# A change to a kernel

A Trainium2 kernel in Tile. Each change is traced through the code before it is run; then its result is given, and at the end why.

## The inputs

From the reference program:

~~~python
D_MODEL = 1024
BATCH = 1
SEQ = 2048
DEPTH = 1
MIX_WIDTH = D_MODEL
HGRN_WIDTH = MIX_WIDTH // 2
HGRN_HEADS = 4
HGRN_HEAD_DIM = HGRN_WIDTH // HGRN_HEADS
GLA_VAL = MIX_WIDTH - HGRN_WIDTH
GLA_HEADS = 4
GLA_KEY = GLA_VAL // 2
GLA_DK = GLA_KEY // GLA_HEADS
GLA_DV = GLA_VAL // GLA_HEADS
GLA_RANK = 16
GLA_GATE_NORM = 16.0
IN_SIZES = (HGRN_WIDTH, HGRN_WIDTH, HGRN_WIDTH, HGRN_WIDTH,
            GLA_KEY, GLA_KEY, GLA_VAL, GLA_VAL, GLA_RANK)
IN_DIM = sum(IN_SIZES)
CHUNK = 64
D_FF = 2816
CONV_W = 3
N_MOD = 6
EPS = 1e-6
kernel_name = "hybrid_hgrn2_gla_convffn_adaln"
_first_inputs = setup_inputs
_narrow_inputs = setup_inputs
_drawn_inputs = setup_inputs
def setup_inputs(seed: int = 0) -> dict:
    key = jax.random.key(seed)
    ks = jax.random.split(key, 20)
    f32 = jnp.float32
    nrm = lambda k, shape, s: jax.random.normal(k, shape, f32) * s
    L, D = DEPTH, D_MODEL
    return {
        "x": nrm(ks[0], (BATCH, SEQ, D), 1.0),
        "c": nrm(ks[1], (BATCH, D), 1.0),
        "ln1_g": 1.0 + nrm(ks[2], (L, D), 0.02),
        "ln2_g": 1.0 + nrm(ks[3], (L, D), 0.02),
        "w_ada": nrm(ks[4], (L, D, N_MOD * D), 0.5 * D ** -0.5),
        "b_ada": nrm(ks[5], (L, N_MOD * D), 0.01),
        "w_in": nrm(ks[6], (L, D, IN_DIM), D ** -0.5),
        "lb_params": nrm(ks[7], (L, HGRN_WIDTH), 0.1),
        "w_gk": nrm(ks[8], (L, GLA_RANK, GLA_KEY), GLA_RANK ** -0.5),
        "b_gk": nrm(ks[9], (L, GLA_KEY), 0.01),
        "gn_a": 1.0 + nrm(ks[10], (L, HGRN_HEAD_DIM), 0.02),
        "gn_b": 1.0 + nrm(ks[11], (L, GLA_DV), 0.02),
        "w_out": nrm(ks[12], (L, MIX_WIDTH, D), MIX_WIDTH ** -0.5),
        "w_up": nrm(ks[13], (L, D, 2 * D_FF), D ** -0.5),
        "conv_w": nrm(ks[14], (L, CONV_W, 2 * D_FF), CONV_W ** -0.5),
        "conv_b": nrm(ks[15], (L, 2 * D_FF), 0.01),
        "w_down": nrm(ks[16], (L, D_FF, D), D_FF ** -0.5),
        "lnf_g": 1.0 + nrm(ks[17], (D,), 0.02),
    }
def setup_inputs(seed=0):
    import zlib
    import numpy as np
    out = dict(_first_inputs(seed))
    spreads = {}
    factors = {}
    for name, (base, spread) in spreads.items():
        noise = np.random.default_rng([zlib.crc32(name.encode()), seed]).standard_normal(out[name].shape)
        drawn = base * np.exp(spread * noise) if base else spread * noise
        out[name] = __import__('jax').numpy.asarray(drawn.astype(out[name].dtype))
    for name, factor in factors.items():
        out[name] = (out[name] * factor).astype(out[name].dtype)
    return out
def setup_inputs(seed=0):
    out = dict(_narrow_inputs(seed))
    wider = {'ln1_g': 7.15,
     'ln2_g': 11.0,
     'b_ada': 5.18,
     'b_gk': 12.0,
     'gn_a': 12.0,
     'gn_b': 12.0,
     'conv_b': 12.0,
     'lnf_g': 3.23}
    for name, times in wider.items():
        mean = out[name].mean()
        out[name] = (mean + times * (out[name] - mean)).astype(out[name].dtype)
    return out
def setup_inputs(seed=0):
    import zlib
    import numpy as np
    out = dict(_drawn_inputs(seed))
    spreads = {}
    factors = {'b_gk': 6.178}
    for name, (base, spread) in spreads.items():
        noise = np.random.default_rng([zlib.crc32(name.encode()), seed]).standard_normal(out[name].shape)
        drawn = base * np.exp(spread * noise) if base else spread * noise
        out[name] = __import__('jax').numpy.asarray(drawn.astype(out[name].dtype))
    for name, factor in factors.items():
        out[name] = (out[name] * factor).astype(out[name].dtype)
    return out
~~~

## The kernel

This version passes the check below. Parts that the changes do not touch are left out, as marked.

~~~python
from collections import defaultdict
from contextlib import ExitStack
import concourse.bass as bass
import concourse.tile as tile
from concourse import mybir
from concourse.masks import make_identity
from concourse._compat import with_exitstack
F32 = mybir.dt.float32
F32R = mybir.dt.float32r
U8 = mybir.dt.uint8
AF = mybir.ActivationFunctionType
ALU = mybir.AluOpType
AX = mybir.AxisListType
ENG = mybir.EngineType
P = 128
S = 2048
D = 1024
KD = D // P
# ... lines 19 to 23 left out
CH = 64
HC = CH // 2
# ... lines 26 to 33 left out
FILL = 5
DOWN_ORDER = list(range(FILL, NF)) + list(range(FILL))
# ... lines 36 to 38 left out
def in_names():
    n = [f"f{h}" for h in range(4)]
    n += ["q0"] + [f"ia{i}" for i in range(4)] + ["q1", "q2", "q3"]
    n += ["kb0", "qb0", "kb1", "qb1"]
# ... lines 43 to 45 left out
def weight_names():
    n = in_names()
    n += [f"o{j}" for j in range(KD)]
    for f in range(NF):
        n += [f"ua{f}", f"uv{f}"]
    return n
@with_exitstack
def kernel_body(
# ... lines 54 to 65 left out
    wt: bass.AP,
# ... lines 67 to 77 left out
):
    nc = tc.nc
    act, vec, pool, pe, sp = nc.scalar, nc.vector, nc.gpsimd, nc.tensor, nc.sync
    WIDX = {n: i for i, n in enumerate(weight_names())}
    lead = ctx.enter_context(tc.tile_pool(name="lead", bufs=1))
    slots = ctx.enter_context(tc.tile_pool(name="slots", bufs=61))
    wsp = ctx.enter_context(tc.tile_pool(name="wsp", bufs=4))
    bigp = ctx.enter_context(tc.tile_pool(name="bigp", bufs=12))
# ... lines 86 to 92 left out
    def slot(dt=F32):
        return slots.tile([P, T], dt, tag="s", name="s")
    def big(dt=F32):
        return bigp.tile([P, BBUF], dt, tag="big", name="big")
# ... lines 97 to 108 left out
    def split_into(hi, lo, src, hi_engine=None, lo_engine=None):
        if hi_engine is None:
            act.copy(hi, src)
        else:
            hi_engine.tensor_copy(hi, src)
        (lo_engine or vec).tensor_tensor(lo, src, hi.bitcast(F32), op=ALU.subtract)
# ... lines 115 to 118 left out
    c_sb = cons([P, KD], "c_sb")
    g1_sb = cons([P, KD], "g1_sb")
    g2_sb = cons([P, KD], "g2_sb")
    lb_sb = cons([P, 4], "lb_sb")
    omlb = cons([P, 4], "omlb")
    wgk_sb = cons([3 * RK, 256], "wgk_sb", F32R)
    bgk_sb = cons([P, 2], "bgk_sb")
    gna_sb = cons([P, P], "gna_sb")
    gnb_sb = cons([P, P], "gnb_sb")
    cw_sb = cons([P, 2 * NF, 3], "cw_sb")
    cb_sb = cons([P, 2 * NF], "cb_sb")
    ones = cons([P, P], "ones")
    ones_r = cons([P, P], "ones_r", F32R)
    resets = cons([P, T], "resets")
    mask = cons([P, P], "mask", U8)
    maskf = slots.tile([P, P], F32, tag="s", name="maskf")
    halo = cons([P, 2 * NF, 2], "halo")
    St = [cons([P, P], f"St{i}") for i in range(6)]
    gain = [cons([P, KD], f"gain{i}") for i in range(2)]
    shift2 = cons([P, KD], "shift2")
    gt = [cons([P, KD], f"gt{i}") for i in range(2)]
    lnf_sb = cons([P, KD], "lnf_sb")
    b1_sb = cons([P, KD, 2], "b1_sb")
    m1_sb = cons([P, KD, 2], "m1_sb")
    sp.dma_start(c_sb, c)
    make_identity(nc, ident)
    pool.memset(ones, 1.0)
    pool.memset(resets, 1.0)
    pool.memset(resets.rearrange("p (c t) -> p c t", t=CH)[:, :, 0:1], 0.0)
    pool.memset(maskf, 1.0)
    pool.affine_select(
        out=maskf,
        in_=maskf,
        compare_op=ALU.is_ge,
        fill=0.0,
        base=0,
        pattern=[[1, P]],
        channel_multiplier=-1,
    )
    vec.tensor_copy(mask, maskf)
    pool.memset(halo, 0.0)
    for t_ in St:
        pool.memset(t_, 0.0)
    def load_rest():
        pool.tensor_copy(ones_r, ones)
        sp.dma_start(g2_sb, g2)
        sp.dma_start(lb_sb, lbp)
        gk_raw = slot()[0 : 3 * RK, 0:256]
        sp.dma_start(gk_raw, wgk)
        act.copy(wgk_sb, gk_raw)
        lo = slice(2 * RK, 3 * RK)
        vec.tensor_tensor(wgk_sb[lo], gk_raw[lo], wgk_sb[lo].bitcast(F32), op=ALU.subtract)
        sp.dma_start(bgk_sb, bgk)
        sp.dma_start(gna_sb, gna)
        sp.dma_start(gnb_sb, gnb)
        sp.dma_start(cw_sb.rearrange("p a b -> p (a b)"), cw)
        sp.dma_start(cb_sb, cb)
        sp.dma_start(lnf_sb, lnf)
        mx, e_, sm = tiny(4, "lba"), tiny(4, "lbb"), tiny(4, "lbc")
        vec.tensor_tensor(mx, lb_sb, lb_sb, op=ALU.max)
        vec.tensor_tensor(mx, lb_sb, mx, op=ALU.subtract)
        act.activation(e_, mx, AF.Exp)
        vec.reciprocal(sm, e_)
# ... lines 182 to 187 stand in the diff
        for hh in range(2):
            acc = slot()
            pool.memset(acc, 0.0)
            sp.dma_start(acc[0:1, :], b_ada[j - 2 : j - 1, hh * T : (hh + 1) * T])
            ada_acc[j].append(acc)
    ada_raw = {}
    def ada_load(j, k):
        ada_raw[j, k] = []
        for hh in range(2):
            raw = slot()
            sp.dma_start(raw, w_ada[k * P : (k + 1) * P, (j - 2) * D + hh * T : (j - 2) * D + (hh + 1) * T])
            ada_raw[j, k].append(raw)
    def ada_tile(j, k):
        for acc, raw in zip(ada_acc[j], ada_raw.pop((j, k))):
            vec.scalar_tensor_tensor(acc, raw, c_sb[:, k : k + 1], acc, op0=ALU.mult, op1=ALU.add)
    def ada_columns(j, ks):
        acc = ada_acc[j]
        pt = bank()
        for k in ks:
            pe.matmul(
                pt[:, k : k + 1], lhsT=acc[k // 4][:, (k % 4) * P : (k % 4 + 1) * P], rhs=ones[:, 0:1], start=True, stop=True
            )
        return pt[:, ks[0] : ks[-1] + 1], slice(ks[0], ks[-1] + 1)
    def ada_norm2(j, ks):
        pt, kc = ada_columns(j, ks)
        if j == 4:
            vec.scalar_tensor_tensor(gain[1][:, kc], pt, 1.0, g2_sb[:, kc], op0=ALU.add, op1=ALU.mult)
        else:
            vec.tensor_copy({2: gt[0], 3: shift2, 5: gt[1]}[j][:, kc], pt)
    ada1_raw = {}
    def ada1_load(k):
        ada1_raw[k] = []
        for n in range(4):
            raw = slot()
            sp.dma_start(raw, w_ada1[k, n])
            ada1_raw[k].append(raw)
    ada1_acc = {}
    def ada1_sum(k, n):
        raw = ada1_raw[k][n]
        if n == 0:
            ada1_acc[k] = slot()
        for m in range(2):
            acc = ada1_acc[k][:, m * 2 * P : (m + 1) * 2 * P]
            src, cs = raw[:, m * 2 * P : (m + 1) * 2 * P], c_sb[:, 2 * n + m : 2 * n + m + 1]
            if n == 0:
                if k == 1:
                    vec.tensor_scalar(acc, src, cs, None, op0=ALU.mult)
                else:
                    act.mul(acc, src, cs)
            else:
                vec.scalar_tensor_tensor(acc, src, cs, acc, op0=ALU.mult, op1=ALU.add)
        if n == 3:
            del ada1_raw[k]
            acc = ada1_acc[k]
            vec.tensor_tensor(acc[:, 0 : 2 * P], acc[:, 0 : 2 * P], acc[:, 2 * P : T], op=ALU.add)
    def ada1_direct(k):
        pt = bank()
        for n, raw in enumerate(ada1_raw.pop(k)):
            for r in range(2):
                for m in range(2):
                    c0 = (2 * r + m) * P
                    i = 2 * n + r
                    pe.matmul(
                        pt[:, m : m + 1],
                        lhsT=raw[:, c0 : c0 + P],
                        rhs=c_sb[:, i : i + 1],
                        start=(i == 0 and m == 0),
                        stop=(i == KD - 1 and m == 1),
# ... lines 256 to 279 left out
        t_ = tiny(n, f"rt{n}")
        vec.tensor_tensor(t_, r, r, op=ALU.mult)
        vec.tensor_tensor(t_, t_, v, op=ALU.mult)
        vec.tensor_scalar(t_, t_, -0.5, 1.5, op0=ALU.mult, op1=ALU.add)
        vec.tensor_tensor(r, r, t_, op=ALU.mult)
# ... lines 285 to 298 left out
    def at(i, fn):
        side[i].append(fn)
# ... lines 301 to 309 left out
    def feature_mm(h, dst):
        def mm(w):
            pt = bank()
            n = 0
            for k in range(KD):
                if k == KD // 2:
                    run_half()
                for wv, hv in split_passes(w[0], h[k]):
                    pe.matmul(
                        pt, lhsT=wv[:, k * P : (k + 1) * P], rhs=hv, start=(n == 0), stop=(n == 3 * KD - 1)
# ... lines 320 to 323 left out
    def token_mm(lhs, i, n, banks):
        def mm(w):
            if i == 0:
                banks.extend(bank() for _ in range(NT))
            for tt in range(NT):
                for k2 in range(2):
                    k = 2 * i + k2
                    ps = split_passes(lhs[k], w[0])
                    for m, (hv, wv) in enumerate(ps):
# ... lines 333 to 352 left out
        hi, lo = slot(F32R), slot(F32R)
# ... lines 354 to 359 left out
    def norm1_load(s):
        xn1[s] = []
        for tt in range(NT):
            r0 = s * T + tt * P
            hv = []
            for hh in range(2):
                t_ = slot()
                sp.dma_start(t_, x[r0 : r0 + P, hh * T : (hh + 1) * T])
# ... lines 368 to 381 left out
    def norm1_loadT(s):
        xT[s] = []
        for k in range(KD):
# ... lines 385 to 399 left out
        hi, lo = slot(F32R)[:, 0:n], slot(F32R)[:, 0:n]
        split_into(hi, lo, acc)
        return hi, lo
    def rstd_row(parts):
        n_ = parts[0].shape[-1]
        pt = bank()[:, 0:n_]
        for n, part in enumerate(parts):
            pe.matmul(pt, lhsT=ones_r, rhs=part, start=(n == 0), stop=(n == 1))
        v, r, t_ = slot()[:, 0:n_], slot()[:, 0:n_], slot()[:, 0:n_]
# ... lines 409 to 411 left out
        vec.tensor_tensor(t_, r, r, op=ALU.mult)
        vec.scalar_tensor_tensor(t_, t_, -0.5, v, op0=ALU.mult, op1=ALU.mult)
        vec.scalar_tensor_tensor(r, t_, 1.5, r, op0=ALU.add, op1=ALU.mult)
# ... lines 415 to 418 left out
        for t_ in xT[s]:
# ... lines 420 to 426 left out
    def norm1_T(s, ks):
        for k in ks:
# ... lines 429 to 433 left out
            vec.scalar_tensor_tensor(lo, t_, shift, hi.bitcast(F32), op0=ALU.add, op1=ALU.subtract)
# ... lines 435 to 447 left out
    def resid_load(s):
        x1[s] = []
        for k in range(4):
            t_ = big()
# ... lines 452 to 456 left out
        t_ = x1_of(s, j)
        vec.scalar_tensor_tensor(t_, t_, gain[1][:, j : j + 1], rrow2[s], op0=ALU.mult, op1=ALU.mult)
        act.activation(t_, t_, AF.Identity, bias=shift2[:, j : j + 1])
        return t_
    def parts_of(src):
        hi, lo = slot(F32R), slot(F32R)
# ... lines 463 to 467 left out
    def c3(t_, n=CH):
        return t_.rearrange("p (c t) -> p c t", t=n)
    class Unit:
        def __init__(self, sc, qscale, st, heads):
            self.sc, self.qscale, self.st, self.heads = sc, qscale, st, heads
        def stage_a(self):
# ... lines 474 to 487 left out
            vec.tensor_tensor(
                c3(r), bv, bv[:, :, CH // 2 : CH // 2 + 1].broadcast_to([P, T // CH, CH]), op=ALU.subtract
            )
            pool.tensor_tensor(
                c3(l_), bv[:, :, CH - 1 : CH].broadcast_to([P, T // CH, CH]), bv, op=ALU.subtract
            )
            self.dl = tiny(T // CH, "dl")
            self.dp = tiny(NT, "dp")
            act.activation(self.dl.unsqueeze(2), bv[:, :, CH - 1 : CH], AF.Exp, scale=sc)
# ... lines 497 to 504 left out
        def stage_b(self):
            k4 = self.k.rearrange("p (n two t) -> p n two t", two=2, t=CH)
            l4 = self.e4.rearrange("p (n two t) -> p n two t", two=2, t=CH)
            dv = self.dl.rearrange("p (n two) -> p n two", two=2)
            kq = slot().rearrange("p (w n t) -> p w n t", w=2, t=CH)
            self.kx, self.qx = kq[:, 0], kq[:, 1]
            vec.tensor_tensor(self.e2, self.k, self.e2, op=ALU.mult)
            pool.tensor_tensor(self.kx, k4[:, :, 0], l4[:, :, 0], op=ALU.mult)
            pool.tensor_tensor(l4[:, :, 1], k4[:, :, 1], l4[:, :, 1], op=ALU.mult)
            pool.tensor_tensor(
                l4[:, :, 0], self.kx, dv[:, :, 1:2].broadcast_to([P, NT, CH]), op=ALU.mult
            )
            self.k = None
        def qmul(self, o_, q_, e_):
            if self.qscale == 1.0:
                vec.tensor_tensor(o_, q_, e_, op=ALU.mult)
            else:
                vec.scalar_tensor_tensor(o_, q_, self.qscale, e_, op0=ALU.mult, op1=ALU.mult)
        def stage_c(self):
            q = self.q
            q4 = q.rearrange("p (n two t) -> p n two t", two=2, t=CH)
            b4 = self.e3.rearrange("p (n two t) -> p n two t", two=2, t=CH)
            dv = self.dl.rearrange("p (n two) -> p n two", two=2)
            pt = bank()
            for p in range(NT):
                pe.transpose(pt[:, p * P : (p + 1) * P], self.e4[:, p * P : (p + 1) * P], ident)
            self.qmul(self.e1, q, self.e1)
            self.qmul(self.qx, q4[:, :, 1], b4[:, :, 1])
            self.qp = []
            for n, hd in enumerate(self.heads):
                rs = slice(hd["lo"], hd["hi"])
                last = n == len(self.heads) - 1
                qp = self.e3 if last else slot()
                if not last:
                    pool.memset(qp[hd["hi"] :], 0.0)
                o4 = qp.rearrange("p (n two t) -> p n two t", two=2, t=CH)
                self.qmul(o4[rs, :, 0], q4[rs, :, 0], b4[rs, :, 0])
                pool.tensor_tensor(
                    o4[rs, :, 1],
                    self.qx[rs],
                    dv[rs, :, 0:1].broadcast_to([hd["hi"] - hd["lo"], NT, CH]),
                    op=ALU.mult,
                )
                self.qp.append(qp)
                if last and hd["lo"]:
                    pool.memset(qp[: hd["lo"]], 0.0)
            self.kt = slot()
            act.copy(self.kt, pt)
            self.q = None
            self.e4 = None
        def stage_d(self):
            self.sct = []
            self.scores(self.heads[0])
        def scores(self, hd):
            kt_t, qt_t = self.e2, self.e1
            lo, hi, v, col = hd["lo"], hd["hi"], hd["v"], hd["col"]
            sb = bank()
            for p in range(NT):
                for r0 in range(0, P, HC):
                    c0, c1 = p * P + r0, p * P + (r0 // CH + 1) * CH
                    pe.matmul(
                        sb[r0 : r0 + HC, c0:c1],
                        lhsT=kt_t[lo:hi, c0 : c0 + HC],
                        rhs=qt_t[lo:hi, c0:c1],
                        start=True,
# ... lines 570 to 582 stand in the diff
            for c0 in range(0, P, HC):
                rs = slice(c0, c0 + HC)
                mk = mask[rs, c0:P].unsqueeze(1).broadcast_to([HC, NT, P - c0])
                vec.copy_predicated(sct[rs, :, c0:P], mk, sv[rs, :, c0:P])
            self.sct.append(sct)
        def stage_d2(self):
            for hd in self.heads[1:]:
                self.scores(hd)
            ub = bank()
            for p in range(NT):
                for hd in self.heads:
                    lo, hi, v, col = hd["lo"], hd["hi"], hd["v"], hd["col"]
                    pe.matmul(
                        ub[lo:hi, p * P : (p + 1) * P],
                        lhsT=self.kt[:, p * P + lo : p * P + hi],
                        rhs=v[p][:, col : col + P],
                        start=True,
                        stop=True,
                    )
            self.sp = slots.tile([P, NT - 1, P], F32, tag="s", name="sprev")
            prev = St[self.st]
            for p in range(NT - 1):
                vec.scalar_tensor_tensor(
                    self.sp[:, p], prev, self.dp[:, p : p + 1], ub[:, p * P : (p + 1) * P], op0=ALU.mult, op1=ALU.add
                )
                prev = self.sp[:, p]
            self.ub = ub
            self.kt = self.kx = self.qx = None
            self.e1 = self.e2 = None
        def stage_e(self):
            self.ob = []
            for n, hd in enumerate(self.heads):
                lo, hi, v, col = hd["lo"], hd["hi"], hd["v"], hd["col"]
                ob = bank()
                for p in range(NT):
                    ps = slice(p * P, (p + 1) * P)
                    sprev = St[self.st] if p == 0 else self.sp[:, p - 1]
                    pe.matmul(ob[:, ps], lhsT=self.sct[n][:, p], rhs=v[p][:, col : col + P], start=True, stop=False)
                    pe.matmul(ob[:, ps], lhsT=self.qp[n][:, ps], rhs=sprev, start=False, stop=True)
                self.ob.append(ob)
            nh = len(self.heads)
            ms = tiny(4 * nh, f"oms{nh}")
            for n in range(nh):
                for p in range(NT):
                    square_mean(self.ob[n][:, p * P : (p + 1) * P], ms[:, 4 * n + p : 4 * n + p + 1], P)
            v = tiny(4 * nh, f"ov{nh}")
            vec.tensor_scalar_add(v, ms, EPS)
            r = tiny(4 * nh, f"or{nh}")
            act.activation(r, v, AF.Ln)
            act.activation(r, r, AF.Exp, scale=-0.5)
            self.v, self.r = v, r
            p = NT - 1
            vec.scalar_tensor_tensor(
                St[self.st],
                self.sp[:, NT - 2],
                self.dp[:, p : p + 1],
                self.ub[:, p * P : (p + 1) * P],
                op0=ALU.mult,
                op1=ALU.add,
            )
            self.ub = self.sct = self.sp = self.e3 = self.qp = None
        def stage_f(self, gn=None):
            self.og = []
            rstd_end(self.v, self.r, 4 * len(self.heads))
            for n, hd in enumerate(self.heads):
# ... lines 648 to 661 left out
        def stage_f2(self):
            for n, hd in enumerate(self.heads):
# ... lines 664 to 671 left out
        def stage_g(self, oT):
            for n, hd in enumerate(self.heads):
# ... lines 674 to 680 left out
    def plan_A(s, hurry):
        base = len(steps)
# ... lines 683 to 710 left out
        if first:
            targets = [pf[0], pf[1], pf[2], pf[3], pkb[0], pkb[1]]
            def start_mm(k):
                def mm(w):
# ... lines 715 to 717 left out
                    for j, t_ in enumerate(targets):
                        if j == (2 if k == 0 else 1):
                            mid(k)
                        for m, (wv, hv) in enumerate(split_passes(w[0], h[k])):
                            pe.matmul(
# ... lines 723 to 726 left out
                                stop=(k == KD - 1 and m == 2),
                            )
                return mm
            for k in range(KD):
# ... lines 731 to 771 left out
        tick["q0"] = add(["q0"], feature_mm(h, pq[0]))
# ... lines 773 to 776 left out
        pout = [[] for _ in range(KD)]
        wo = {}
        def part(j, ks):
            if 0 in ks:
                pout[j].append(bank())
            for k in ks:
                for m, (wv, hv) in enumerate(split_passes(wo[j], oT[k])):
                    pe.matmul(
# ... lines 785 to 788 left out
                        stop=(k == KD - 1 and m == 2),
                    )
            if KD - 1 in ks:
                del wo[j]
        def parts(js, ks):
            def mm(w):
                if 0 in ks:
                    wo.update(zip(js, w))
                for j in js:
# ... lines 798 to 804 left out
        for j in range(4, KD):
# ... lines 806 to 818 left out
        def evac_ga(tt):
# ... lines 820 to 822 left out
            for n, pt in enumerate(bga[tt]):
# ... lines 824 to 826 left out
            act.copy(gx["t"][:, tt, 1], pt[:, T // 2 : T // 2 + RK])
# ... lines 828 to 833 left out
        def evac_copy(banks, dst, tt):
            t_ = slot()
            act.copy(t_, banks[tt])
# ... lines 837 to 858 left out
        def parts_r():
            r = gx["t"]
            for n in (0, 2):
                act.copy(r[:, :, n].bitcast(F32R), r[:, :, 1])
            vec.tensor_tensor(r[:, :, 1].bitcast(F32R), r[:, :, 1], r[:, :, 0], op=ALU.subtract)
        def turn_r():
# ... lines 865 to 868 left out
            act.copy(gx["r"], pt)
# ... lines 870 to 872 left out
        def gk(j):
# ... lines 874 to 880 left out
            act.activation(a, a, AF.Ln, bias=1.0)
            vec.tensor_tensor(m, m, a, op=ALU.subtract)
            gunits[j].lf = m
            if j:
                del gx["r"]
        def evac_kb(j):
            t_ = slot()
            act.copy(t_, pkb[j].pop())
            gunits[j].k = t_
        def evac_qb(j):
            t_ = slot()
            act.copy(t_, pqb[j].pop())
            gunits[j].q = t_
        u0, u1 = gunits
        t_r = tick["ga3"] + 1
        at(t_r, parts_r)
        at_half(t_r, turn_r)
        for hd in range(4):
            at(t_r + hd // 2, lambda hd=hd: logf(hd))
        for j in range(2):
            at(tick["f3" if first else f"kb{j}"] + 1, lambda j=j: evac_kb(j))
            at(tick[f"qb{j}"] + 1, lambda j=j: evac_qb(j))
            at(t_r + 1 + j, lambda j=j: gk(j))
        at(t_r + 2, units[0].stage_a)
        at(t_r + 3, units[0].stage_b)
        at(t_r + 3, u0.stage_a)
        at(t_r + 4, u0.stage_b)
        at(t_r + 5, u0.stage_c)
        at(t_r + 5, u1.stage_a)
        at(t_r + 6, u1.stage_b)
        at(t_r + 7, u1.stage_c)
        i3 = tick["ia3"] + 1
        at(i3, units[1].stage_a)
        at(i3 + 1, units[1].stage_b)
        at(i3 + 2, units[2].stage_a)
        at(i3 + 3, units[2].stage_b)
        at(i3 + 4, units[3].stage_a)
        at(i3 + 5, units[3].stage_b)
        for i, u in enumerate(units):
            at(tick[f"q{i}"] + 1, lambda u=u, i=i: (take_q(u, pq[i]), u.stage_c()))
        v3 = tick["vb3"]
        D_ = [tick["q0"] + 2, v3 + 3, v3 + 4, v3 + 5]
        for i, u in enumerate(units):
            at(D_[i], u.stage_d)
            at_half(D_[i], u.stage_d2)
            at_half(D_[i] + 1, u.stage_e)
            at(D_[i] + 2, u.stage_f)
            at(D_[i] + 3, lambda u=u: u.stage_g(oT))
        for j, u in enumerate(gunits):
            at(v3 + 1 + j, u.stage_d)
            at_half(v3 + 1 + j, u.stage_d2)
            at(v3 + 2 + j, u.stage_e)
            at(v3 + 3 + j, lambda u=u: u.stage_f(gnb_sb))
        tg = tick["gb3"] + 1
        at(tg, gate_gb)
        at(tg, u0.stage_f2)
        at(tg + 1, lambda: u0.stage_g(oT))
        at(tg + 1, u1.stage_f2)
        at(tg + 2, lambda: u1.stage_g(oT))
# ... lines 940 to 946 stand in the diff
            vec.scalar_tensor_tensor(xt, pout[j].pop(), gt[0][:, j : j + 1], xt, op0=ALU.mult, op1=ALU.add)
            nacc[s] = sq_add(nacc.get(s), xt, vec if j >= 6 and hurry else pool)
            if j >= 4:
                sp.dma_start(x1_d[s][j - 4], x1[s][j - 4][:, 0:D])
            if j == KD - 1:
                nacc[s] = row_parts(nacc[s])
        def norm2_rstd():
            rrow2[s] = rstd_row(nacc.pop(s))
        for j in range(KD):
            at(tick[f"o{j}"] + 1, lambda j=j: out_evac(j))
        if hurry:
            at(end, lambda: between.append(norm2_rstd))
        else:
            at(end + 1, norm2_rstd)
        return tick, end
    class hT_proxy:
        def __init__(self, s):
            self.s = s
        def __getitem__(self, k):
            return hT[self.s][k]
    cap = [None]
    big_pairs = [0]
    between = []
    def names_before(i):
        return sum(len(steps[n][0]) for n in range(i))
    def plan_ffn(sg):
        s0, s1 = 2 * sg, 2 * sg + 1
        A = acts_d[sg]
        B = {n: [] for n in ("T1", "T2", "T3", "T4", "22", "12")}
        info = {"first": len(steps)}
        stores = []
        def flush():
            while stores:
                dst, src = stores.pop(0)
                sp.dma_start(dst, src)
        def taps(idx):
            return [cw_sb[:, idx, j : j + 1] for j in range(3)]
        fore = {}
        def conv_unit(f, m, pa, pv):
            res = []
            for idx, pt in ((f, pa), (NF + f, pv)):
                t_ = slot()
                w0, w1, w2 = taps(idx)
                act.activation(t_, pt, AF.Identity, scale=w2, bias=cb_sb[:, idx : idx + 1])
                vec.scalar_tensor_tensor(t_[:, 1:T], pt[:, 0 : T - 1], w1, t_[:, 1:T], op0=ALU.mult, op1=ALU.add)
                vec.scalar_tensor_tensor(t_[:, 2:T], pt[:, 0 : T - 2], w0, t_[:, 2:T], op0=ALU.mult, op1=ALU.add)
                hl = halo[:, idx, :]
                vec.scalar_tensor_tensor(t_[:, 0:1], hl[:, 1:2], w1, t_[:, 0:1], op0=ALU.mult, op1=ALU.add)
                vec.scalar_tensor_tensor(t_[:, 0:2], hl, w0, t_[:, 0:2], op0=ALU.mult, op1=ALU.add)
                vec.tensor_copy(hl, pt[:, T - 2 : T])
                res.append(t_)
            ta, tv = res
            act.activation(ta, ta, AF.Silu)
            vec.tensor_tensor(ta, ta, tv, op=ALU.mult)
            stores.append((A[f][:, m * T : (m + 1) * T], ta))
            if m:
                made[f] = fore.pop(f), ta, tv
        def plain(f, m):
            def mm(w):
# ... lines 1006 to 1020 left out
        def build(name):
            s0k = [x1_of(s0, k) for k in range(4)]
            if name == "T1":
# ... lines 1024 to 1026 left out
                for k in range(4):
                    vec.tensor_tensor(s0k[k], h12[k], s0k[k], op=ALU.subtract)
# ... lines 1029 to 1031 left out
            elif name == "T2":
                for k in range(4):
                    vec.tensor_tensor(s0k[k], x1_of(s1, k + 4), s0k[k], op=ALU.subtract)
                src = s0k
            elif name == "T3":
                src = [x1_of(s1, k) for k in range(4)]
                for k in range(4):
                    vec.tensor_tensor(src[k], x1_of(s1, k + 4), src[k], op=ALU.subtract)
            else:
                src = [x1_of(s0, k + 4) for k in range(4)]
                for k in range(4):
                    vec.tensor_tensor(src[k], src[k], s0k[k], op=ALU.subtract)
# ... lines 1044 to 1049 left out
        ua, uv, r1, r24 = {}, {}, {}, {}
# ... lines 1051 to 1054 left out
            return tuple(wsp.tile([P, WBUF], F32R, tag=f"w{c}", name=f"w{c}") for c in ("hi", "lo"))
        def load_u(f):
            for d_, n in ((ua, "ua"), (uv, "uv")):
                d_[f] = big()
                sp.dma_start(d_[f][:, 0:D], wt[WIDX[f"{n}{f}"]])
        def sum1(f):
            r1[f] = big()
            vec.tensor_tensor(r1[f][:, 0:T], uv[f][:, 0:T], uv[f][:, T:D], op=ALU.add)
        def sum3(f):
            vec.tensor_tensor(uv[f][:, 0:T], ua[f][:, 0:T], uv[f][:, 0:T], op=ALU.subtract)
        def sum24(f):
            r24[f] = big()
            vec.tensor_tensor(r24[f][:, 0:T], r1.pop(f)[:, 0:T], ua[f][:, 0:T], op=ALU.subtract)
            vec.tensor_tensor(r24[f][:, T:D], ua.pop(f)[:, T:D], r24[f][:, 0:T], op=ALU.subtract)
        def hi_of(dst, f, src, n):
            dst[f] = pair()
            act.copy(dst[f][0][:, 0:n], src[f][:, 0:n])
        def lo_of(dst, f, src, n):
            hi, lo = dst[f]
            vec.tensor_tensor(lo[:, 0:n], src[f][:, 0:n], hi[:, 0:n].bitcast(F32), op=ALU.subtract)
# ... lines 1075 to 1098 left out
        def open_ct(f, c):
            ct[c, f] = big()
            act.copy(ct[c, f][:, 0:2], halo[:, f + c * NF, :])
        def save_halo(f, c):
            act.copy(halo[:, f + c * NF, :], ct[c, f][:, D : D + 2])
        def tap_act(f, c):
            idx = f + c * NF
            cvt[c, f] = big()
# ... lines 1107 to 1131 left out
        def diff_a(f):
            n = DOWN_ORDER.index(f)
            b1, b2, t_ = made[f]
            if n < NF // 2:
                vec.tensor_tensor(t_, b2, b1, op=ALU.subtract)
                stores.append((T_d[sg][0][n], t_))
                del made[f]
            else:
                b12 = partner[f][1]
                vec.tensor_tensor(b12, b2, b12, op=ALU.subtract)
                stores.append((T_d[sg][2][n - NF // 2], b12))
        def diff_b(f):
# ... lines 1144 to 1148 left out
            vec.tensor_tensor(t1, b2, t1, op=ALU.subtract)
            vec.tensor_tensor(t_, b1, t1, op=ALU.subtract)
# ... lines 1151 to 1160 left out
        def c21(f):
            act.copy(ct[1, f][:, 2 : 2 + T], X.pop(f))
        def copy5(f):
            p5[f] = slot()
            act.copy(p5[f], Y[f])
        def weights_first(f):
            sum1(f)
            hi_of(w1_, f, r1, T)
            hi_of(wA, f, ua, D)
            lo_of(wA, f, ua, D)
# ... lines 1171 to 1174 left out
        def strassen(f, prev, nxt, nxt2, prev2):
# ... lines 1176 to 1185 left out
            def t1():
# ... lines 1187 to 1190 left out
                act.copy(ct[0, f][:, 2 : 2 + T], X[f])
            def t2():
# ... lines 1193 to 1198 left out
                hi_of(w3, f, uv, D)
# ... lines 1200 to 1204 left out
            def t3():
                P6(f)
                lo_of(w3, f, uv, D)
                del uv[f]
# ... lines 1209 to 1216 left out
            def t4():
# ... lines 1218 to 1221 left out
                act.copy(ct[0, f][:, 2 + T : 2 + D], X[f])
# ... lines 1223 to 1225 left out
                if nxt is not None:
                    hi_of(wA, nxt, ua, D)
# ... lines 1228 to 1231 left out
            def t5():
# ... lines 1233 to 1235 left out
                if nxt is not None:
                    lo_of(wA, nxt, ua, D)
# ... lines 1238 to 1252 left out
            def s_cap():
                if nxt is None:
                    cap[0] = names_before(info["i1"] + FILL)
                    big_pairs[0] = 2
# ... lines 1257 to 1284 left out
        SF = list(range(FILL, NF))
        i0 = len(steps)
        at(i0, lambda: cap.__setitem__(0, names_before(i0 + FILL)))
        at(i0, lambda: table(SET_SILU))
        for f in range(FILL):
            add([f"ua{f}", f"uv{f}"], plain(f, 0))
        at(i0 + 1, lambda: build("T1"))
        at(i0 + 2, lambda: build("22"))
        at(i0 + 2, lambda: build("T2"))
        at(i0 + 3, lambda: build("T3"))
        at(i0 + 3, lambda: load_u(SF[0]))
        at(i0 + 4, lambda: build("T4"))
        at(i0 + 4, lambda: load_u(SF[1]))
        at(i0 + 4, lambda: weights_first(SF[0]))
        for n, f in enumerate(SF):
# ... lines 1300 to 1302 left out
        i1 = len(steps)
        for f in range(FILL):
            add([f"ua{f}", f"uv{f}"], plain(f, 1))
        SEQ = ("P1", "P2", "P5", "P6", "P3", "P7", "P4")
        raw, op, wraw, wop, xf = {}, {}, {}, {}, {}
# ... lines 1308 to 1310 left out
        def load_op(ci, p):
            a, b = ([DOWN_ORDER[DOWN_AT[ci] + n + h * NF // 2] for n in range(DOWN_PAIRS[ci])] for h in range(2))
            for n in range(DOWN_PAIRS[ci]):
# ... lines 1314 to 1323 left out
                raw[ci, p, n] = slot()
                sp.dma_start(raw[ci, p, n], src)
        def split_op(ci, p, n):
            op[ci, p, n] = parts_of(raw.pop((ci, p, n)))
# ... lines 1328 to 1330 left out
        def load_w(u):
# ... lines 1332 to 1334 left out
            for b in WA_OF[p]:
                t_ = big()[:, 0:n]
# ... lines 1337 to 1341 left out
        def prep_w(u):
# ... lines 1343 to 1349 left out
            elif p == "P6":
                src = chain[jp]
                vec.tensor_tensor(src, src, r[0], op=ALU.subtract)
            elif p == "P3":
                vec.tensor_tensor(src, src, chain.pop(jp), op=ALU.subtract)
            elif p == "P7":
                vec.tensor_tensor(src, r[0], r[1], op=ALU.subtract)
# ... lines 1357 to 1389 left out
        def keep(name, jp, src):
            snap[name, jp] = slot()
            act.copy(snap[name, jp], src)
# ... lines 1393 to 1396 left out
        def after(u, cols=slice(0, T)):
# ... lines 1398 to 1418 left out
        def unit(u):
            ci, p, jp = units[u]
            halves = split_last and ci == 1 and p == "P4"
            def mm(w):
# ... lines 1423 to 1452 left out
                if sg == 0 and u == len(units) - 4:
                    cap[0] = None
                    big_pairs[0] = 4
# ... lines 1456 to 1461 left out
        def finish(m, cols=whole):
            s = s0 + m
            r = rstd_row(facc.pop((m, cols.start, cols.stop)))
            for j in range(KD):
                t_ = xf[m, j][:, cols]
                vec.scalar_tensor_tensor(t_, t_, lnf_sb[:, j : j + 1], r, op0=ALU.mult, op1=ALU.mult)
                sp.dma_start(out[j * P : (j + 1) * P, s * T + cols.start : s * T + cols.stop], t_)
                if cols.stop == T:
                    del xf[m, j]
        at(i1 + 2, lambda: load_op(0, "P1"))
        at(i1 + 4, lambda: load_op(0, "P2"))
        at(i1 + 3, lambda: [split_op(0, "P1", n) for n in range(DOWN_PAIRS[0])])
        at(i1 + 4, lambda: [load_w(u) for u in range(W_LOAD)])
        at(i1 + 4, lambda: [prep_w(u) for u in range(W_PREP)])
        def last_diffs():
            flush()
            for g in list(made):
                diff_a(g)
                diff_b(g)
        i2 = len(steps)
        at(i2, last_diffs)
        at(i2, lambda: table(SET_LNEXP))
        n_u = len(units) - (4 if split_last else 0)
        for u in range(n_u):
            add([], unit(u), "unit")
        info["last"] = i2 + 28
        e_ = len(steps)
        if sg == 0:
            at(e_, lambda: finish_parts(1))
            at(e_ + 1, lambda: finish(1))
            at(e_ + 2, lambda: finish_parts(0))
            at(e_ + 3, lambda: finish(0))
        else:
            def half_unit(u, cols):
                prepare = unit(u)
                jp = units[u][2]
                def mm(w):
                    if cols.start == 0:
                        prepare(w)
                    dproduct(u, DX[jp], False, cols)
                    after(u, cols)
                return mm
            for n in range(2):
                cols = slice(n * T // 2, (n + 1) * T // 2)
                for u in range(n_u, len(units)):
                    add([], half_unit(u, cols), "unit")
            at(e_ + 1, lambda: finish_parts(1))
            at(e_ + 2, lambda: finish(1))
            at(e_ + 5, lambda: finish_parts(0, slice(0, T // 2)))
            at(e_ + 6, lambda: finish(0, slice(0, T // 2)))
            at(e_ + 8, lambda: (finish_parts(0, slice(T // 2, T)), finish(0, slice(T // 2, T))))
        info["i1"] = i1
        return info
    def plan_norm1(s, i0, i1, per=2):
        at(i0, lambda: norm1_loadT(s))
        at(i0 + 1, lambda: norm1_sums(s))
        at(i0 + 2, lambda: norm1_parts(s))
        at(i0 + 3, lambda: norm1_stats(s))
        for n in range(KD // per):
            at(i1 + n, lambda n=n: norm1_T(s, range(per * n, per * (n + 1))))
# ... lines 1522 to 1548 stand in the diff
            at(info["i1"], lambda: norm1_loadT(s2))
            at(info["i1"] + 1, lambda: (norm1_sums(s2), xT.pop(s2)))
            at(info["i1"] + 2, lambda: norm1_parts(s2))
            at(i5 - 26, lambda: norm1_stats(s2))
            at(i5 + 21, lambda: norm1_loadT(s2))
            for n in range(4):
                at(i5 + 24 + n, lambda n=n: norm1_T(s2, (2 * n, 2 * n + 1)))
    seq = [n for names, _, _ in steps for n in names]
    raws, wsplit = {}, {}
    cur = [0, 0]
    START = [f"f{h}" for h in range(4)] + ["kb0", "kb1"]
    ws_d = [dram.tile([P, 6, D], F32, name=f"wsd{c}") for c in range(2)]
    parts_d = {}
    first_use = {}
    for i, n in enumerate(seq):
# ... lines 1564 to 1570 stand in the diff
            return ws_d[c][:, START.index(n)]
        if (n, c) not in parts_d:
            w = 2 * GW if n[:2] == "ga" else D
# ... lines 1574 to 1580 stand in the diff
    def w_flush(n=None):
        for dst, src in wstores[:n]:
            sp.dma_start(dst, src.bitcast(F32))
        del wstores[:n]
    def limit():
        return len(seq) if cap[0] is None else cap[0]
    def w_used(step):
        for i in [i for i in live if last_use[i] <= step]:
            del live[i]
    def w_load_one(i, bigs_only=False):
        kinds = list(live.values())
        if kinds.count("wsp") < 4 and not bigs_only:
            live[i] = "wsp"
            hl = [wsp.tile([P, WBUF], F32R, tag=f"w{c}", name=f"w{c}") for c in ("hi", "lo")]
        elif kinds.count("big") < big_pairs[0]:
            live[i] = "big"
            hl = [big(F32R) for _ in range(2)]
        else:
            return False
        res = []
        for c, t_ in enumerate(hl):
            src = part_of(seq[i], c)
            t_ = t_[:, 0 : src.shape[-1]]
            sp.dma_start(t_.bitcast(F32), src)
            res.append(t_)
        wsplit[i] = tuple(res)
        return True
    def w_load(bigs_only=False):
        while cur[1] < limit() and is_loaded(cur[1]) and w_load_one(cur[1], bigs_only):
            cur[1] += 1
            cur[0] = max(cur[0], cur[1])
    def w_dma(upto):
        while cur[0] < min(upto, limit()):
            i = cur[0]
            if is_loaded(i):
                break
            t_ = big()
            if seq[i][0] == "s":
                t_ = t_[:, 0 : 6 * P]
                sp.dma_start(t_, ws[int(seq[i][1:])])
            elif seq[i][:2] == "ga":
                t_ = t_[:, 0 : 2 * GW]
                sp.dma_start(t_, wg[int(seq[i][2:])])
            else:
                t_ = t_[:, 0:D]
                sp.dma_start(t_, wt[WIDX[seq[i]]])
            raws[i] = t_
            cur[0] += 1
    def w_split(upto, need=False):
        while cur[1] < min(upto, limit()):
            i = cur[1]
            if is_loaded(i):
                if not w_load_one(i):
                    assert not need, seq[i]
                    return
                cur[1] += 1
                cur[0] = max(cur[0], cur[1])
                continue
            w_dma(i + 1)
            hi, lo = (wsp.tile([P, WBUF], F32R, tag=f"w{c}", name=f"w{c}") for c in ("hi", "lo"))
            raw = raws.pop(i)
            n = raw.shape[-1]
            hi, lo = hi[:, 0:n], lo[:, 0:n]
            split_into(hi, lo, raw, lo_engine=pool if seq[i][0] == "s" else None)
            live[i] = "wsp"
            wsplit[i] = (hi, lo)
            if seq[i][0] == "s":
                k = int(seq[i][1:])
                for c, t_ in enumerate((hi, lo)):
                    wstores.append((ws_d[c][:, :, k * P : (k + 1) * P], t_.rearrange("p (j c) -> p j c", c=P)))
            elif seq[i] in again:
                for c, t_ in enumerate((hi, lo)):
                    wstores.append((part_of(seq[i], c), t_))
# ... lines 1654 to 1665 left out
    with tc.manual_schedule(engines={ENG.Activation, ENG.DVE, ENG.PE, ENG.Pool, ENG.SP}):
# ... lines 1667 to 1672 left out
        def start_sums(k, ns):
            if k < KD:
# ... lines 1675 to 1683 left out
        def mid(k):
            if k + 3 < KD:
# ... lines 1686 to 1689 left out
            if k + 1 < KD:
# ... lines 1691 to 1711 left out
        for k in range(KD):
# ... lines 1713 to 1716 left out
    for i, (names, mm, kind) in enumerate(steps):
        if i < KD:
# ... lines 1719 to 1750 left out
def layouts(inputs):
# ... lines 1752 to 1754 left out
    def feat(w, c0):
        return w[:, c0 : c0 + P].reshape(KD, P, P).transpose(1, 0, 2).reshape(P, D)
# ... lines 1757 to 1759 left out
    def one(n):
        if n[0] == "f":
            return feat(w_in, FA + P * int(n[1:]))
        if n[:2] == "qb":
            return feat(w_in, QB + P * int(n[2:]))
        if n[:2] == "kb":
            return feat(w_in, KB + P * int(n[2:]))
        if n[0] == "q":
            return feat(w_in, QA + P * int(n[1:]))
        if n[:2] in ("ia", "vb", "gb"):
            return tok(w_in, int(n[2:]), {"ia": IA, "vb": VB, "gb": GB}[n[:2]])
        if n[0] == "o":
            return feat(w_out, P * int(n[1:]))
        if n[:2] == "ua":
            return feat(w_up, P * int(n[2:]))
        return feat(w_up, DFF + P * int(n[2:]))
    wt = np.stack([one(n) for n in weight_names()])
    w_ada, b_ada = f("w_ada")[0], f("b_ada")[0].reshape(6, D)
    ada1 = np.stack([w_ada[:, D : 2 * D], w_ada[:, 0:D]], axis=1)
    ada1 = ada1.reshape(KD, P, 2, KD, P).transpose(3, 1, 0, 2, 4)
    col = lambda a: a.reshape(-1, P).T
    rep = lambda a: np.broadcast_to(a.reshape(1, -1), (P, a.size))
    arrays = {
# ... lines 1783 to 1787 left out
        "w_ada1": ada1.reshape(KD, P, 4, T).transpose(0, 2, 1, 3),
        "b_ada1": b_ada[[1, 0]].reshape(2, KD, P).transpose(2, 1, 0).reshape(P, 2 * KD),
        "w_ada": w_ada[:, 2 * D :],
        "b_ada": b_ada[2:],
        "ws": np.concatenate([w_in[:, FA : FA + T], w_in[:, KB : KB + 2 * P]], axis=1).reshape(KD, P, 6 * P),
        "wt": wt,
        "wd": w_down.reshape(NF, P, KD, P)[DOWN_ORDER].transpose(2, 1, 0, 3).reshape(KD, P, DFF),
# ... lines 1795 to 1822 left out
~~~

## The check

Each version is built for the chip and then run in the instruction-level simulator with its race detector on. The run must end, and the outputs must be finite and agree with the reference within bounds. A version can fail by a data race, a semaphore race, a deadlock, NaN or inf, wrong values, a read of memory that it has not written, or a refusal by the build. The simulator fills memory that was never written with NaN and refuses most reads of bytes that still belong to an earlier tile. Tile gives a tile its slot at its first write; tiles of one tag take their slots in the order in which the code first writes them, while other ready work may be reordered; a deadlock over slots is found when the kernel is built.

## Change 1, to the kernel above

~~~diff
--- before.py
+++ after.py
@@ -182,6 +182,7 @@
         vec.tensor_tensor(sm, e_, sm, op=ALU.mult)
         vec.tensor_tensor(lb_sb, sm, sm, op=ALU.subtract)
         vec.tensor_scalar(omlb, lb_sb, -1.0, 1.0, op0=ALU.mult, op1=ALU.add)
+        ada_start(2)
     ada_acc = {}
     def ada_start(j):
         ada_acc[j] = []
@@ -570,13 +571,15 @@
                         stop=True,
                         tile_position=(lo, r0),
                     )
-                pe.matmul(
-                    sb[0:CH, p * P + CH : (p + 1) * P],
-                    lhsT=self.kx[lo:hi, p, :],
-                    rhs=self.qx[lo:hi, p, :],
-                    start=True,
-                    stop=True,
-                )
+                for r0 in range(0, CH, HC):
+                    pe.matmul(
+                        sb[r0 : r0 + HC, p * P + CH : (p + 1) * P],
+                        lhsT=self.kx[lo:hi, p, r0 : r0 + HC],
+                        rhs=self.qx[lo:hi, p, :],
+                        start=True,
+                        stop=True,
+                        tile_position=(lo, r0),
+                    )
             sct = slot().rearrange("p (n t) -> p n t", t=P)
             pool.memset(sct, 0.0)
             sv = sb.rearrange("p (n t) -> p n t", t=P)
@@ -940,7 +943,7 @@
         at(tick["gb0"], lambda: resid_load(s))
         at(tick["gb0"], lambda: big_pairs.__setitem__(0, 2))
         if s:
-            at(base, lambda: big_pairs.__setitem__(0, 4))
+            at(base, lambda: big_pairs.__setitem__(0, 2 if s % 2 else 4))
         at(end, lambda: big_pairs.__setitem__(0, 0))
         def out_evac(j):
             xt = x1_of(s, j)
@@ -1522,27 +1525,49 @@
     def plan_norm2(s, i1):
         for n in range(4):
             at(i1 + n, lambda n=n: norm2_T(s, (2 * n, 2 * n + 1)))
-    ada_seq = [(j, k) for j in (2, 4, 3, 5) for k in range(KD)]
-    def plan_ada(i0, i1):
-        def one(j, k):
-            if k == 0:
-                ada_start(j)
-            ada_tile(j, k)
-        for n, (j, k) in enumerate(ada_seq):
-            i = i0 + 2 * n if j == 2 else i1 + n - KD
-            at(i - 1, lambda j=j, k=k: ada_load(j, k))
-            at(i, lambda j=j, k=k: one(j, k))
-            if k == KD - 1:
-                at(i + 2, lambda j=j: ada_norm2(j, range(0, 4)))
-                at(i + 3, lambda j=j: (ada_norm2(j, range(4, 8)), ada_acc.pop(j)))
+    def plan_ada(js, at_steps):
+        it = iter(at_steps)
+        for j in js:
+            for k in range(KD):
+                i = next(it)
+                if k == 0 and j != 2:
+                    at(i - 2, lambda j=j: ada_start(j))
+                at(i - 1, lambda j=j, k=k: ada_load(j, k))
+                at(i, lambda j=j, k=k: ada_tile(j, k))
+            at(i + 2, lambda j=j: ada_norm2(j, range(0, 4)))
+            at(i + 3, lambda j=j: (ada_norm2(j, range(4, 8)), ada_acc.pop(j)))
+    AHEAD = [f"{c}{f}" for f in range(FILL) for c in ("ua", "uv")]
+    ahead = {}
+    def plan_ahead(i0):
+        def load(n):
+            ahead[n] = big()
+            sp.dma_start(ahead[n][:, 0:D], wt[WIDX[n]])
+        def split(n):
+            raw, hi = ahead[n][:, 0:D], big(F32R)[:, 0:D]
+            act.copy(hi, raw)
+            vec.tensor_tensor(raw.bitcast(F32R), raw, hi.bitcast(F32), op=ALU.subtract)
+            ahead[n] = hi, raw
+        def store(n):
+            for c, t_ in enumerate(ahead.pop(n)):
+                sp.dma_start(part_of(n, c), t_.bitcast(F32) if c == 0 else t_)
+        for k, n in enumerate(AHEAD):
+            at(i0 + k, lambda n=n: load(n))
+            at(i0 + k + 1, lambda n=n: split(n))
+            at(i0 + k + 2, lambda n=n: store(n))
+        at(i0, lambda: big_pairs.__setitem__(0, 1))
+        at(i0 + len(AHEAD) + 2, lambda: big_pairs.__setitem__(0, 2))
     for sgi in range(2):
         s0, s1 = 2 * sgi, 2 * sgi + 1
         tick0, end0 = plan_A(s0, False)
         if sgi == 0:
-            plan_ada(tick0["ga0"] + 1, end0 + 1)
+            plan_ada((2,), range(tick0["ga0"] + 1, end0, 2))
         plan_norm1(s1, tick0["gb0"], tick0["gb3"] + 1)
         tick1, end1 = plan_A(s1, True)
         plan_norm2(s0, tick1["gb3"] + 1)
+        if sgi == 0:
+            busy = range(tick1["qb1"], tick1["q0"] + 1)
+            plan_ada((4, 3, 5), [i for i in range(end0 + 1, end1) if i not in busy])
+            plan_ahead(end0 + 1)
         info = plan_ffn(sgi)
         if sgi == 0:
             s2, i5 = s1 + 1, info["last"]
@@ -1564,7 +1589,7 @@
         first_use.setdefault(n, i)
     again = set()
     for i, n in enumerate(seq):
-        if n in START or first_use[n] != i:
+        if n in START or n in AHEAD or first_use[n] != i:
             again.add(n)
     def part_of(n, c):
         if n in START:
@@ -1574,7 +1599,7 @@
             parts_d[n, c] = dram.tile([P, w], F32, name=f"wp{n}_{c}")
         return parts_d[n, c]
     def is_loaded(i):
-        return seq[i][0] != "s" and (seq[i] in START or first_use[seq[i]] != i)
+        return seq[i][0] != "s" and (seq[i] in START or seq[i] in AHEAD or first_use[seq[i]] != i)
     live = {}
     now = [0]
     wstores = []
~~~

### Trace

1. Diff in order, no judgement.
 - `load_rest` ends with `ada_start(2)`: two `s` slots, two Pool memsets, two SP loads of a `b_ada` row.
 - `scores`: one 64-row matmul on `kx`/`qx` becomes two 32-row ones with `tile_position=(lo, r0)`, into the same bank `sb`.
 - `big_pairs` at `base` becomes 2 for odd `s`; `s`=2 keeps 4.
 - `plan_ada` takes a list of js and a step iterator; `ada_start` moves to `i - 2` for j≠2.
 - `plan_ahead` is new: for ua0, uv0 … ua4, uv4 it loads, splits and stores through tag `big` and DRAM `part_of`.
 - Call sites: j=2 on every second step from ga0+1; (4, 3, 5) on steps of the second chunk outside `busy`.
 - `again` and `is_loaded` now count AHEAD names as stored.

2. Hunk 1. Is `ada_start` bound when it is called? It is defined after `load_rest` in the same body. The visible lines that define `load_rest` do not call it, and `ada_acc` and `ada_start` are bound just below. The call site is left out, in later code. The accumulator is zeroed over 128 partitions by Pool, then SP writes row 0 of it; Tile tracks that write after write. Every `ada_tile(2, k)` comes from ga0+1 onward. The two slots now stay live from startup to ga0+18. With 61 slots and the startup lines left out, no total can be formed.

3. Hunk 2. For p=0, the loop above writes rows 0:32 cols 0:64, rows 32:64 cols 32:64, rows 64:96 cols 64:128, and rows 96:128 cols 96:128. The new loop: r0=0 gives rows 0:32 cols 64:128 from `kx[lo:hi, 0, 0:32]`; r0=32 gives rows 32:64 cols 64:128 from `kx[lo:hi, 0, 32:64]`. For p=3 the columns are 448:512, the end of the bank. The union equals the old 64-row output.
 Is the tile position legal? Output starts at partition 0 or 32, matching r0; the operands start at lo, matching the row. The Trainium skill's TensorE page requires just that.
 Can `start=True` hurt a neighbour? Its PSUM page says `first_mm` clears bits, not data, over the bank and quadrants written. Each matmul is a whole group by itself, so no partial sum is lost.
 The reads `sv[rs, :, c0:P]` for c0=0, 32, 64, 96 touch only columns that were written. Closed by that union.

4. Row tiles in one bank: could two collide? Each `scores` call takes its own `bank()` and uses one `lo`. The heads with other row tiles write other banks. Closed.

5. `plan_ahead` bytes. `load(n)`: big, DMA from `wt[WIDX[n]]`, width D. `split(n)`: `act.copy(hi, raw)`, then `raw.bitcast(F32R)` = raw − hi, in place, element for element. The ACT read of raw precedes the DVE overwrite, a tracked write after read. `store(n)`: hi to `part_of(n, 0)` as F32, raw to `part_of(n, 1)`. This matches `split_into` plus `w_flush`: hi rounded, lo = src − hi. Dtypes on each DMA are F32 on both sides, so HWDGE does no cast.

6. Big slots, limit 12, in program order. Registration runs k upward, so at a shared step the order is store(k−2), split(k−1), load(k). Offset 1: raw0. Offset 2: hi0, raw1, three live. Offset 3: store0 gives back two, then hi1 and raw2, again three. A middle offset is the same; the last store is at offset 12. Beside them: x1 of `s0`, 4 bigs, and at most two weight pairs, 4 bigs, if two pairs were taken at `base` before the setting of 1. 4+4+3 = 11, under 12. `resid_load(s1)` adds 4 at gb0, after four f, four ia and the other projections by the constraints visible on `D_` and `i3`. If the stores are through by then, 4+4+4 = 12 with `big_pairs` 2, which fits exactly. The add order in lines 731 to 771 is left out, but the change to 2 keeps the count from exceeding 12.

7. Who writes `part_of("ua0")` before `w_load_one` reads it? The store is issued by end0+12 or so. A load can run at most four wsp pairs plus two big pairs ahead of the current name. The chunk has about 36 names, so ua0 is reachable only near the o names. DRAM comes from a Tile pool, the same path as `wstores`, so the load waits for the store's completion. Closed by program order and that tracking.

8. Would the fill steps fail `assert not need`? Each needs two names; `w_load_one` grants up to four live wsp. `plain(f, 1)` takes the same two names by this loaded path. Names of earlier steps are dropped by `w_used`. `part_of`, `again` and `AHEAD` are bound before the step loop. Closed.

9. Schedule of (4, 3, 5): 24 steps are needed from `range(end0 + 1, end1)` less qb1..q0. Four each of f, ga, ia, q, vb, gb plus four kb/qb make 28, then the o steps. With qb1, ia0–3, q0 busy (6), the values run 1..10, then 17 onward; j=3 ends at 22, so `shift2` is complete at 25. `norm2_T(s0)` begins at gb3+1, about 28. Does gain[1] come sooner? Yes, at 11. A longer busy window would tighten this; lines 731 to 771 are left out, and nothing printed shows it.

10. `ada_start(j)` at `i − 2` precedes `ada_load` at `i − 1` and `ada_tile` at `i`; no accumulator is read before its memset. `ada_acc.pop(j)` at `i + 3` follows both column calls. The next j's accumulators overlap by two slots for a few steps. `ada_columns` takes one bank briefly; its new steps fall among gb and o matmuls, whose bank totals are left out.

11. Weighing. The printed lines give correct values, legal operands and stored-before-read weights. The remaining risk is slot or bank pressure (deadlock) and the tightness of `shift2`, neither shown. The riskiest new access is the DRAM load of AHEAD weights, closed by the stores at end0+12 and Tile's tracking. The forecast is a pass.

Verdict before the run: it passes the check (chance of passing: 71 in 100).

### Result

The version passed the check.

## Why change 1 passed

A near version deadlocked:

~~~text
DeadlockException: Deadlock detected!
Tile big_4995 (needed by I-4996, InstDMACopy from kernel.py::455) is waiting for a slot of tag 'big' (without tag= or offset=, a tile's tag is its name) of pool 'bigp' (bufs=12); all of that tag's slots are held by big_2416, big_2419, big_2422, big_2425, big_4490, big_4491, big_4494, big_4495, big_4498, big_4499, big_4934, big_4935.
If the tiles on a line above must be live at the same time, raise bufs= for their tag or give some of them another tag.
  line 1844, in kernel: with tile.TileContext(nc) as tc:
~~~

From that version to this one:

~~~diff
--- before.py
+++ after.py
@@ -944,5 +944,5 @@
         at(tick["gb0"], lambda: big_pairs.__setitem__(0, 2))
         if s:
-            at(base, lambda: big_pairs.__setitem__(0, 4))
+            at(base, lambda: big_pairs.__setitem__(0, 2 if s % 2 else 4))
         at(end, lambda: big_pairs.__setitem__(0, 0))
         def out_evac(j):
@@ -1556,5 +1556,5 @@
             at(i0 + k + 2, lambda n=n: store(n))
         at(i0, lambda: big_pairs.__setitem__(0, 1))
-        at(i0 + len(AHEAD) + 2, lambda: big_pairs.__setitem__(0, 4))
+        at(i0 + len(AHEAD) + 2, lambda: big_pairs.__setitem__(0, 2))
     for sgi in range(2):
         s0, s1 = 2 * sgi, 2 * sgi + 1
~~~

Tag `big`, with `bufs=12`, is where the near version broke. The near version's message lists twelve holders: `big_2416`, `big_2419`, `big_2422`, `big_2425`, then four pairs with adjacent ids, from `big_4490`/`big_4491` to `big_4934`/`big_4935`. Likely the first four are the residual tiles of `s0`, from `for k in range(4): t_ = big()`, still needed by the FFN, and the pairs are weights from `hl = [big(F32R) for _ in range(2)]`. That is 4 + 8 = 12, so `big_4995`, needed by a DMA copy, finds no slot; likely it is a tile of `resid_load(s1)`.

The only lines that differ are the two ceilings on `big_pairs[0]`: `2 if s % 2 else 4` at `base`, and `__setitem__(0, 2)` after the AHEAD stores. The gate `kinds.count("big") < big_pairs[0]` then allows two pairs in the second chunk: 4 + 4 leaves four slots, just enough for the residual tiles of `s1`. While AHEAD tiles live, at most three of them add to that: 4 + 4 + 3 = 11. Which of the two lines admitted the fourth pair is not shown by the message.

The rule comes from the message: a tile whose tag has every slot held must wait, and the build reports a deadlock when that wait cannot end. A full tag alone is only a wait; what kept the four pairs from being released first is not shown.

On a chip. No chip run of this version is shown, and a pass in the simulator leaves that open.

The trace in hindsight. Step 6 decided it: its sums 4 + 4 + 3 = 11 and 4 + 4 + 4 = 12 recount correctly, and the near version's twelve holders match four residual tiles plus four pairs. Step 11 names the DRAM load of the AHEAD weights as the riskiest access and slot pressure as a remaining risk; the near run shows that slot pressure on the `big` tag was a real one. Step 9 rests on left-out lines for the step order, as do the slot and bank totals in steps 2 and 10. The pass settles that those slots and banks suffice and, in the simulator, that the gains arrive in time.

To carry over. When a change lets extra tiles share a tag with prefetched weights, add up the long-lived tiles, the prefetch ceiling and the next block of loads against `bufs`, at each step where the ceiling is set.
